# A change to a kernel

A Trainium2 kernel in raw Bass. Each change is traced through the code before it is run; then its result is given, and at the end why.

## The inputs

From the reference program:

~~~python
D_MODEL = 1024
BATCH = 1
SEQ = 512
DEPTH = 2
CHUNK = 64
N_MIXERS = 2
N_SSD_LAYERS = (DEPTH + 1) // 2
N_SWA_LAYERS = DEPTH // 2
EPS = 1e-6
D_FF = 4 * D_MODEL
SSD_HEAD_DIM = 64
SSD_INNER = (3 * D_MODEL) // 2
SSD_HEADS = SSD_INNER // SSD_HEAD_DIM
SSD_GROUPS = 4
SSD_STATE = 128
SSD_CONV = 4
SSD_GN = SSD_GROUPS * SSD_STATE
SSD_CONV_DIM = SSD_INNER + 2 * SSD_GN
SSD_IN = SSD_INNER + SSD_CONV_DIM + SSD_HEADS
SWA_HEAD_DIM = 64
SWA_Q_HEADS = D_MODEL // SWA_HEAD_DIM
SWA_KV_HEADS = 4
SWA_WINDOW = 128
SWA_WINDOW_CHUNKS = SWA_WINDOW // CHUNK
SWA_Q_WIDTH = SWA_Q_HEADS * SWA_HEAD_DIM
SWA_KV_WIDTH = SWA_KV_HEADS * SWA_HEAD_DIM
SWA_IN = SWA_Q_WIDTH + 2 * SWA_KV_WIDTH
MEM_TOKENS = 256
MEM_HEADS = 4
MEM_HEAD_DIM = 128
MEM_WIDTH = MEM_HEADS * MEM_HEAD_DIM
REL_BUCKETS = 32
REL_MAX_DIST = 128
kernel_name = "hybrid_ssd_swa_sink_memxattn_trunk"
~~~

The reference program's inputs, by name, type and shape:

~~~text
x: float32 [1, 512, 1024]
mem: float32 [1, 256, 1024]
ssd_w_in: float32 [1, 1024, 4632]
ssd_conv_w: float32 [1, 4, 2560]
ssd_conv_b: float32 [1, 2560]
ssd_dt_bias: float32 [1, 24]
ssd_A_log: float32 [1, 24]
ssd_D: float32 [1, 24]
ssd_gate_norm: float32 [1, 1536]
ssd_w_out: float32 [1, 2048, 1024]
swa_w_in: float32 [1, 1024, 2048]
swa_sinks: float32 [1, 16]
swa_w_out: float32 [1, 1536, 1024]
rel_bias: float32 [32, 16]
mem_norm: float32 [2, 1024]
w_mem_kv: float32 [2, 1024, 1024]
norm_mix_pre: float32 [2, 1024]
norm_mix_post: float32 [2, 1024]
norm_mlp_pre: float32 [2, 1024]
norm_mlp_post: float32 [2, 1024]
w_up: float32 [2, 1024, 4096]
w_down: float32 [2, 4096, 1024]
~~~

## The kernel

This version passes the check below. Parts that the changes do not touch are left out, as marked.

~~~python
import math
from contextlib import ExitStack
import numpy as np
import concourse.bass as bass
from concourse import mybir
F32 = mybir.dt.float32
F32R = mybir.dt.float32r
ALU = mybir.AluOpType
ACT = mybir.ActivationFunctionType
AX = mybir.AxisListType
P = 128
T, D, FF, M = 512, 1024, 4096, 256
KT, NT, MT = D // P, T // P, M // P
# ... lines 14 to 33 left out
PROD, UP, DOWN = 7, 13, 14
PAIRS, STEPS = 3, 14
# ... lines 36 to 78 left out
M5, M2, M3, M1, M4, M7, M6 = range(PROD)
# ... lines 80 to 88 left out
WEIGHT_SUM = {M2: (0, (5, 11)), M1: (2, (8, 14)), M7: (1, (6, 12)), M6: (3, (10, 16))}
# ... lines 90 to 97 left out
C11, C22, C12, C21 = range(4)
# ... lines 99 to 125 left out
def build(nc, a, out):
    ctx = ExitStack()
    with ctx:
# ... lines 129 to 133 left out
        at = [base]
# ... lines 135 to 151 left out
        after = put("after", [P, P])
# ... lines 153 to 161 left out
        stat = put("stat", [P, 8, 16])
# ... lines 163 to 218 left out
        g_post = put("g_post", [P, D], F32, 8)
# ... lines 220 to 237 left out
        w_sum = put("w_sum", [P, 2, 512], F32, 0)
        o1 = put("o1", [P, 2, 512], F32, 16)
        e_sum = put("e_sum", [P, 2, 512], F32, 20)
        junk1 = put("junk1", [P, D], F32, 24)
# ... lines 242 to 281 left out
        def up_left(r):
# ... lines 283 to 285 left out
            at = (slice(None), slice(4 * kh, 4 * kh + 4), slice(256 * th, 256 * th + 256))
# ... lines 287 to 296 left out
        def halves(t):
            return (o1[:, t, :], o0[:, t, :]) if t < 2 else (o0[:, t, :], e_sum[:, t - 2, :])
# ... lines 299 to 304 left out
        G = [ctx.enter_context(nc.psum_tensor(f"G{i}", [P, 512], F32)) for i in range(4)]
        X = [ctx.enter_context(nc.psum_tensor(f"X{i}", [P, 512], F32)) for i in range(4)]
# ... lines 307 to 316 left out
        BANKS = {M5: (G[0], G[1]), M2: (G[2], G[3]), M3: (G[0], G[1]), M1: (X[0], X[1]), M4: (G[2], G[3]),
# ... lines 318 to 336 left out
        ss0_done, bias0_done, og_done, ss1_done, root_done = (
            sem(n) for n in ("ss0_done", "bias0_done", "og_done", "ss1_done", "root_done"))
        og1_done, h_half, h_done, hs_done, hroot_done = (
            sem(n) for n in ("og1_done", "h_half", "h_done", "hs_done", "hroot_done"))
# ... lines 341 to 366 left out
        prod_tile0 = sem("prod_tile0")
        m5_kept, w_done, c12_kept, e_done, e_full, c21_kept, w_full, late_done = (
            sem(n) for n in ("m5_kept", "w_done", "c12_kept", "e_done", "e_full", "c21_kept", "w_full", "late_done"))
# ... lines 370 to 372 left out
        p_copied, c_made, up_relu = sem("p_copied"), sem("c_made"), sem("up_relu")
# ... lines 374 to 377 left out
        o_sent = sem("o_sent")
        skew = nc.dram_tensor("bias_rows", (QH, CH * REL), F32, kind="Internal").ap()
        cs_rows = nc.dram_tensor("cs_rows", (UNITS, SR * P), F32, kind="Internal").ap()
        tsum = [nc.dram_tensor(f"tsum{i}", (4, FF // 2, 512), F32, kind="Internal").ap() for i in range(2)]
        def product_ready(eng, i, r, t):
            if t == 0:
                eng.wait_ge(prod_tile0, PROD * i + r + 1)
            else:
                eng.wait_ge(panel_done, P_DOWN[i] + 8 * r + 8)
# ... lines 387 to 393 left out
        def _(sp):
            def load(src, blk, q):
                p = 4 * blk + q
                if p < 4 * B_W0 + 2:
                    sp.wait_ge(lo_done, p - 3)
                    if p == 4 * B_MEM + 6:
                        sp.wait_ge(panel_done, 4 * B_Q0 + 4)
                else:
                    sp.wait_ge(lo_done, p - 1)
                sp.dma_start(raw_of(blk, q)[:, :, :], src).then_inc(
# ... lines 404 to 408 left out
            def load_group(g, q):
                if g > 0:
                    sp.wait_ge(lo_done, 4 * B_GRP[g] + q - 3)
                place = raw_of(B_GRP[g], q)
                sp.dma_start(place[:, :, 0:384], cols(SI + 384 * g, 384)[q]).then_inc(raw_in[q], 16)
                sp.dma_start(place[:, :, 384:512], cols(2 * SI + P * g, P)[q]).then_inc(raw_in[q], 16)
            def load_rows(v):
                c = v % NT
                if v == 0:
                    sp.wait_ge(cs_out, 16)
                if v >= 3:
                    sp.wait_ge(s_y, v - 2)
# ... lines 421 to 429 left out
            for t in range(NT):
                sp.dma_start(x_tok[:, t, :], x_of_tile[t]).then_inc(x_in[t], 16)
            for q in range(2):
                load_group(0, q)
            for t in range(MT):
                sp.dma_start(mem_tok[t][:, :], a["mem"][0][P * t:P * t + P, :]).then_inc(mem_in, 16)
# ... lines 436 to 451 left out
            def gains(post, pre, i_post, i_pre):
                sp.dma_start(g_post[:, :], a[post][i_post:i_post + 1, :].to_broadcast([P, D])).then_inc(g_post_in, 16)
                if pre is not None:
                    sp.dma_start(g_pre[:, :], a[pre][i_pre:i_pre + 1, :].to_broadcast([P, D])).then_inc(g_pre_in, 16)
            v = view(a["ssd_w_out"][0], 0, 2)
            x_rows = a["x"][0].rearrange("(t p) d -> t p d", p=P)
            for j in range(2):
                for q in range(8):
                    load(v[q, j], B_W0 + 2 * j + q // 4, q % 4)
                    if (j, q) == (0, 7):
                        sp.wait_ge(y_tr, 12)
                        gains("norm_mix_post", "norm_mlp_pre", 0, 0)
                    elif (j, q) == (1, 3):
                        sp.wait_ge(ma_o, MH)
                        for t in range(NT):
                            sp.dma_start(h[:, t, :], x_rows[t]).then_inc(h_in, 16)
            def right(i, r, q):
                rows = slice(256 * q, 256 * q + 256)
                if r in WEIGHT_SUM:
                    src = tsum[i][WEIGHT_SUM[r][0]][rows, :]
                else:
                    f, j = {M5: (0, 1), M3: (1, 1), M4: (1, 0)}[r]
                    src = a["w_down"][i][2048 * f:2048 * f + 2048, 512 * j:512 * j + 512][rows, :]
                return src.rearrange("(k p) n -> p k n", p=P)
            def mlp(i, blk):
# ... lines 477 to 480 left out
                def block_panel(role, g, q):
                    kh, j = int(role[0]) - 1, 2 + 2 * g + int(role[1]) - 1
                    x = raw_place(role, g, q)
                    sp.dma_start(up_raw[x][:, :, :], up[2 * kh + q, j]).then_inc(ring_in[x % 4], 16)
                for g in range(PAIRS):
                    first = 4 * blk + up_panel(g - 1, 0)
                    if g == 0:
                        sp.wait_ge(panel_done, 4 * blk)
                    for q in range(2):
                        if g > 0:
                            sp.wait_ge(up_sum, 24 * i + 8 * (g - 1) + SUM_IN[P4] + q + 1)
                        block_panel("11", g, q)
                    for role, r in (("12", P7), ("22", P3), ("21", P4)):
                        for q in range(2):
                            if g > 0:
                                sp.wait_ge(lo_done, first + 2 * r + q + 1)
                            elif q == 0 and role != "21":
                                sp.wait_ge(lo_done, 4 * blk + (7 if role == "12" else 8))
                            block_panel(role, g, q)
                for r in range(PROD):
                    if r in WEIGHT_SUM:
                        for x in range(4):
                            sp.wait_ge(sum_in[x], 16 * WEIGHT_SUM[r][1][i])
                    for q in range(8):
                        n = 8 * r + q
                        if n < 4:
                            if n == 2:
                                sp.wait_ge(up_sum, 24 * i + 8 * (PAIRS - 1) + SUM_IN[P4] + 1)
                            else:
                                sp.wait_ge(lo_done, 4 * blk + up_panel(PAIRS - 1, 2 * (P7, P3, P2, P4)[n]) + 1)
                        else:
                            sp.wait_ge(lo_done, P_DOWN[i] + n - 3)
                        if n == 20:
                            sp.wait_ge(panel_done, P_DOWN[i] + 16)
                            sp.wait_ge(h_done, 8 * i + 4)
                            sp.wait_ge(u_tok_done, 8 * i + 4)
# ... lines 517 to 520 left out
                        sp.dma_start(down_raw[n % 4][:, :, :], right(i, r, q)).then_inc(ring_in[n % 4], 16)
            mlp(0, B_F0)
            v = view(a["swa_w_in"][0], QH * CH, 1)
            for q in range(4):
                sp.wait_ge(lo_done, 4 * B_KV + q - 3)
                sp.dma_start(down_raw[q][:, :, :], v[q, 0]).then_inc(ring_in[q], 16)
# ... lines 527 to 531 left out
            for n in range(12):
                load(v[n % 6, n // 6], B_W1 + n // 4, n % 4)
                if n == 7:
                    sp.wait_ge(a_o, NCH)
                    gains("norm_mix_post", "norm_mlp_pre", 1, 1)
            mlp(1, B_F1)
            o = out[0].rearrange("(t p) d -> t p d", p=P)
# ... lines 539 to 547 stand in the diff
            ps.memset(upper[:, :], 1.0).then_inc(pool_step, 1)
            ps.memset(after[:, :], 1.0).then_inc(pool_step, 1)
            ps.wait_ge(pool_step, 3)
            ps.affine_select(out=ident[:, :], in_=ident[:, :], compare_op=ALU.not_equal, fill=1.0,
                             base=0, pattern=[[-1, P]], channel_multiplier=1).then_inc(consts, 1)
# ... lines 553 to 558 left out
            def skip_diagonal(g):
                gh = slice(SR * g, SR * g + SR)
                ps.tensor_tensor(DI[:, :, :], ident[:, :].unsqueeze(1).to_broadcast([P, SR, P]),
                                 bcast[:, 2, gh].unsqueeze(2).to_broadcast([P, SR, P]),
                                 ALU.mult).then_inc(s_di, 1)
            def weight_copy(i, x, r, done):
                rows = slice(512 * r, 512 * r + 512)
                src = a["w_down"][i][0:2048, 0:512] if x < 2 else tsum[i][0 if x == 2 else 2]
                if done:
                    ps.wait_ge(sum_in[r], 16 * done)
                ps.dma_start(tsum[i][x][rows, :], src[rows, :]).then_inc(sum_in[r], 16)
            def weight_add(i, x, f, j, r, done):
                rows = slice(512 * r, 512 * r + 512)
                src = a["w_down"][i][2048 * f:2048 * f + 2048, 512 * j:512 * j + 512][rows, :]
                ps.wait_ge(sum_in[r], 16 * done)
                ps.dma_start(tsum[i][x][rows, :], src, accum_op=ALU.add).then_inc(sum_in[r], 16)
# ... lines 575 to 597 left out
            for v in range(UNITS):
                g, c = divmod(v, NT)
                gh = slice(SR * g, SR * g + SR)
# ... lines 601 to 617 left out
                if c < NT - 1:
# ... lines 619 to 622 left out
                    ps.tensor_tensor(Xdec[n % 2][:, :, :], xtok[v % 2][:, 0:384].rearrange("p (h d) -> p h d", d=HD),
                                     aftdt[:, c, gh].unsqueeze(2).to_broadcast([P, SR, HD]),
                                     ALU.mult).then_inc(s_xdec, 1)
                if 0 < c < NT - 1:
                    ps.wait_ge(s_state, sts(v - 1))
                    ps.wait_ge(s_off, offs(v))
                    ps.tensor_tensor(state[:, :, :], state[:, :, :],
                                     tot[:, c, gh].unsqueeze(2).to_broadcast([P, SR, HD]),
                                     ALU.mult).then_inc(s_decayed, 1)
# ... lines 632 to 636 left out
        def _(act):
# ... lines 638 to 640 left out
            def hi(blk, q):
                if isinstance(blk, int) and 4 * blk + q >= N_PANELS:
                    return
                src = raw_of(blk, q)
# ... lines 645 to 653 left out
                if isinstance(blk, int) and B_MEM <= blk < B_W0:
                    for k in range(2):
                        gain = g_mem[(blk - B_MEM) // 2][:, 2 * q + k:2 * q + k + 1]
                        part = act.activation(whi[q][:, k, :], src[:, k, :], ACT.Copy, scale=gain)
                    part.then_inc(hi_done, 1)
                    return
                act.activation(whi[q][:, :, :], src[:, :, :], ACT.Copy).then_inc(hi_done, 1)
# ... lines 661 to 663 left out
            def token_rms(t, src, junk):
                act.activation(junk, src, ACT.Square, accum_out=tok_rms[:, 0, t:t + 1]).then_inc(tok_sq, 1)
# ... lines 666 to 668 left out
            def u0_hi(k):
                act.wait_ge(tr_ready, k + 1)
                bank = (G + X)[k]
# ... lines 672 to 914 left out
            def first_squares(m, src):
                for t in range(NT):
# ... lines 917 to 919 left out
                        act.wait_ge(ss0_done, 4 * m + t)
                    act.activation((junk1 if m % 2 else junk)[:, 0:512], src(t), ACT.Square,
                                   accum_out=stat[:, 0, 4 * m + t:4 * m + t + 1]).then_inc(ss0_done, 1)
            def norm_out(m, t):
                c = 4 * m + t
# ... lines 925 to 933 stand in the diff
                               accum_out=stat[:, 2, c:c + 1]).then_inc(ss1_done, 1)
                act.wait_ge(ss1_done, c + 1)
                act.wait_ge(bias0_done, m + 1)
                act.activation(stat[:, 3, c:c + 1], stat[:, 2, c:c + 1], ACT.Sqrt, bias=stat[:, 1, c:c + 1],
                               scale=1.0 / D).then_inc(root_done, 1)
            def norm_in(m, t):
                c = 4 * m + t
                act.wait_ge(h_done, c + 1)
                act.activation((junk1 if m % 2 else junk)[:, :], h[:, t, :], ACT.Square,
                               accum_out=stat[:, 5, c:c + 1]).then_inc(hs_done, 1)
                act.wait_ge(hs_done, c + 1)
                act.activation(stat[:, 6, c:c + 1], stat[:, 5, c:c + 1], ACT.Sqrt, bias=eps[:, 0:1],
# ... lines 946 to 952 left out
            def u_copy(i, t):
                act.wait_ge(uhi_ready, U0[2 * i + 2] + 2 * t + 2)
                act.wait_ge(ulo_ready, U0[2 * i + 2] + 2 * t + 2)
                for x in range(2):
                    at = slice(P * t + 64 * x, P * t + 64 * x + 64)
                    cp = act.activation(u_raw[i][:, :, 0:4, at],
# ... lines 959 to 1004 left out
            def mlp(i, f0, blk):
# ... lines 1006 to 1028 left out
                def relu_out(g, c, src):
                    place = up_out(g, c)
                    for t in range(2):
                        at = slice(512 * t, 512 * t + 512)
                        done = act.activation(place[:, at], place[:, at] if src is None else src[t][:, :], ACT.Relu)
                    done.then_inc(up_relu, 1)
                def square_out(g, c):
                    act.wait_ge(up_relu, 12 * i + 4 * g + c + 1)
# ... lines 1037 to 1040 left out
                def up_step(g, k):
# ... lines 1042 to 1059 left out
                    elif k == 2 * P6:
                        up_after(g, 2 * P5 + 1)
                        if g > 0:
                            act.wait_ge(c_made, 2 * (PAIRS * i + g))
# ... lines 1064 to 1073 left out
                    elif k == 2 * P3 + 1:
                        act.wait_ge(c_made, 2 * (PAIRS * i + g) + 2)
# ... lines 1076 to 1085 left out
                def right_hi(n):
                    act.wait_ge(ring_in[n % 4], 16 * (RING_TURNS * i + 2 * PAIRS + n // 4 + 1))
                    act.wait_ge(panel_done, P_DOWN[i] + n - 3)
                    act.activation(whi[n % 4][:, :, :], down_raw[n % 4][:, :, :], ACT.Copy).then_inc(hi_done, 1)
                def left_parts(r, c):
                    if r in SUM_OF:
                        act.wait_ge(left_sum, 16 * i + 4 * SUM_RANK[SUM_OF[r]] + c + 1)
                    else:
                        act.wait_ge(hidsq_done, 24 * i + (16 if r < M3 else 24))
                    if r == M5 and c < 2:
                        act.wait_ge(panel_done, 4 * blk + up_panel(PAIRS - 1, 2 * (P5, P6)[c] + 1) + 1)
# ... lines 1097 to 1118 left out
                for r in range(PROD):
                    for q in range(8):
# ... lines 1121 to 1128 left out
                        if (r, q) == (M2, 0):
                            for t in range(2):
                                product_ready(act, i, M5, t)
                                act.activation(w_sum[:, t, :], BANKS[M5][t][:, :], ACT.Copy).then_inc(m5_kept, 1)
                        elif (r, q) == (M1, 0):
                            for t in range(2):
                                product_ready(act, i, M3, t)
                                act.activation(o1[:, t, :], BANKS[M3][t][:, :], ACT.Copy).then_inc(c12_kept, 1)
                        elif (r, q) == (M7, 0):
                            for t in range(2):
                                product_ready(act, i, M4, t)
                                act.activation(o0[:, 2 + t, :], BANKS[M4][t][:, :], ACT.Copy).then_inc(c21_kept, 1)
# ... lines 1141 to 1244 left out
        def _(dve):
# ... lines 1246 to 1250 left out
            def lo(blk, q):
# ... lines 1252 to 1254 left out
                if isinstance(blk, int) and B_MEM <= blk < B_W0:
                    for k in range(2):
                        gain = g_mem[(blk - B_MEM) // 2][:, 2 * q + k:2 * q + k + 1]
                        part = dve.scalar_tensor_tensor(out=wlo[q][:, k, :], in0=raw_of(blk, q)[:, k, :], scalar=gain,
# ... lines 1259 to 1262 left out
                src = raw_of(blk, q)
# ... lines 1264 to 1268 left out
            def token_norm(t, src, dst):
                dve.wait_ge(tok_root, t + 1)
                link(dve.reciprocal(tok_rms[:, 2, t:t + 1], tok_rms[:, 1, t:t + 1]))
                dve.tensor_scalar(dst, src, tok_rms[:, 2, t:t + 1], None, ALU.mult).then_inc(tok_norm, 1)
            def u0_lo(k):
                dve.wait_ge(uhi_ready, k + 1)
                bank = (G + X)[k]
# ... lines 1276 to 1289 left out
            dve.tensor_scalar(par[:, 92:192], X[2][:, 3 * P:3 * P + 100], 0.5, None, ALU.mult).then_inc(par_done, 1)
            dve.wait_ge(tok_root, NT)
            link(dve.reciprocal(tok_rms[:, 2, NT - 1:NT], tok_rms[:, 1, NT - 1:NT]))
            dve.tensor_scalar(xn[:, NT - 1, 0:P], ident[:, :], tok_rms[:, 2, NT - 1:NT], None,
                              ALU.mult).then_inc(tok_norm, 1)
# ... lines 1295 to 1341 left out
            def maxima(i, B, n):
# ... lines 1343 to 1346 left out
                dve.tensor_scalar(msum[:, 1, j:j + 2], msum[:, 0, j:j + 2], -1.0, None, ALU.mult).then_inc(ma_neg, 1)
# ... lines 1348 to 1354 left out
            def memory_step(i, mp, yh, yl, B, n, next_panel):
# ... lines 1356 to 1361 left out
                dve.tensor_tensor(mp[tp][:, :, :], mp[tp][:, :, :],
                                  msum[:, 3, j:j + 2].unsqueeze(2).to_broadcast([P, 2, M]), ALU.mult).then_inc(ma_p, 1)
# ... lines 1364 to 1369 left out
            def z_out(j, banks):
                for b in banks:
                    dve.wait_ge(z_tanh, 4 * j + b + 1)
                    dve.scalar_tensor_tensor(out=sz[:, b, j, :], in0=tanh[b % 2][:, :], scalar=1.0,
                                             in1=G[b][:, :], op0=ALU.add, op1=ALU.mult).then_inc(bank_free[b], 1)
            def convolve_pair(o, b0, n):
                for b in (b0, b0 + 1):
                    dve.wait_ge(bank_free[b], n + 1)
                for x, w in enumerate((2, 1, 0)):
                    for b in (b0, b0 + 1):
# ... lines 1380 to 1383 left out
                        dve.scalar_tensor_tensor(out=c, in0=xconv[o][:, b, 0:T - (TAPS - 1 - w)],
                                                 scalar=conv_w[:, w, ch:ch + 1], in1=c, op0=ALU.mult,
                                                 op1=ALU.add).then_inc(conv_ready if w == 0 else conv_step, 1)
            def silu_pair(o, b0):
                for b in (b0, b0 + 1):
                    dve.wait_ge(x_tanh, 4 * o + b + 1)
                    dve.scalar_tensor_tensor(out=xconv[o][:, b, :], in0=tanh[b % 2][:, :], scalar=1.0,
                                             in1=conv[b][:, :], op0=ALU.add, op1=ALU.mult).then_inc(xbc_done, 1)
            def unit_masked(v):
# ... lines 1393 to 1395 left out
                dve.tensor_tensor(CBm[:, :], X[2][:, 384:512], upper[:, :], ALU.mult).then_inc(s_cbm, 1)
            def unit_within(v):
# ... lines 1398 to 1409 left out
                dve.tensor_tensor(csrow[v % 3][:, :, :], csrow[v % 3][:, :, :], Kseg[:, :, :],
                                  ALU.mult).then_inc(s_m, 1)
            def unit_state(v):
# ... lines 1413 to 1421 left out
                else:
                    dve.wait_ge(s_decayed, decs(v))
                    dve.tensor_tensor(state[:, :, :], new, state[:, :, :], ALU.add).then_inc(s_state, 1)
            def unit_gate(v):
# ... lines 1426 to 1435 left out
                dve.scalar_tensor_tensor(out=zv, in0=y, scalar=0.5, in1=zv, op0=ALU.mult,
                                         op1=ALU.mult).then_inc(s_gated, 1)
            def gate_scale(g, n=0):
# ... lines 1439 to 1442 left out
                for c in range(NT):
                    v = NT * g + c
                    zv = sz_t[:, c, 384 * g:384 * g + 384]
                    dve.tensor_scalar(zv, zv, gsum[:, 1, v:v + 1], None, ALU.mult).then_inc(gate_done, 1)
# ... lines 1447 to 1451 left out
            def first_steps(blk, q):
                if (blk, q) == (0, 1):
                    dve.wait_ge(dthi_done, 1)
                    dve.tensor_tensor(dtlo, dtw[:, :, :], dthi.bitcast(F32), ALU.subtract).then_inc(dtlo_done, 1)
                    dve.tensor_tensor(pair[:, :], ident[0:2 * SH, 0:SH], ident[0:2 * SH, SH:2 * SH],
                                      ALU.add).then_inc(dtlo_done, 1)
                elif (blk, q) == (1, 0):
                    softplus()
                elif (blk, q) == (1, 3):
                    dve.wait_ge(cs_exp, 1)
                    dve.tensor_tensor(row(R_AFTDT), row(R_AFT), row(R_DT), ALU.mult).then_inc(aftdt_done, 1)
# ... lines 1463 to 1531 left out
                if q == 6:
                    memory_lo(0, ymhi0, ymlo0, BM, MH - 1)
            def first_bias(m):
                dve.wait_ge(ss0_done, 4 * m + 4)
                dve.tensor_scalar(stat[:, 1, 4 * m:4 * m + 4], stat[:, 0, 4 * m:4 * m + 4], 1.0 / D, EPS,
                                  ALU.mult, ALU.add).then_inc(bias0_done, 1)
            def gained(m, t):
                c = 4 * m + t
# ... lines 1540 to 1546 stand in the diff
                    dve.wait_ge(h_done, c - 1)
                dve.tensor_tensor(og[t % 2][:, :], X[t][:, :], g_post[:, 512:1024], ALU.mult).then_inc(og1_done, 1)
            def add_out(m, t):
                c = 4 * m + t
                dve.wait_ge(root_done, c + 1)
                link(dve.reciprocal(stat[:, 4, c:c + 1], stat[:, 3, c:c + 1]))
                if m % 2 == 0:
                    dve.wait_ge(bank_free[t], F_DOWN[m] + 1)
                    lower, upper_half = o0[:, t, :], og[t % 2][:, :]
                else:
                    dve.wait_ge(og_done, 4 * (m // 2) + t + 1)
                    lower, upper_half = (halves(t)[1], halves(t)[0]) if t < 2 else halves(t)
                if m == 0:
                    dve.wait_ge(h_in, 16 * NT)
                if m % 2 and t < 2:
                    dve.wait_ge(og1_done, c + 1)
# ... lines 1563 to 1570 stand in the diff
                link(dve.reciprocal(stat[:, 7, c:c + 1], stat[:, 6, c:c + 1]))
                dve.wait_ge(u_tr, c)
                dve.wait_ge(g_pre_in, 16 * (m + 1))
                dve.wait_ge(h_done, c + 1)
                dve.scalar_tensor_tensor(out=u_tok[:, :], in0=h[:, t, :], scalar=stat[:, 7, c:c + 1], in1=g_pre[:, :],
                                         op0=ALU.mult, op1=ALU.mult).then_inc(u_tok_done, 1)
            def u_lo(m, t):
                for x in range(2):
                    at = (slice(None), slice(None), slice(P * t + 64 * x, P * t + 64 * x + 64))
                    dve.wait_ge(uhi_ready, U0[m + 2] + 2 * t + x + 1)
# ... lines 1581 to 1590 stand in the diff
                    add_out(m, 0)
                    scaled(m, 0)
                    gained(m, 1)
                    add_out(m, 1)
# ... lines 1595 to 1601 stand in the diff
                    u_lo(m, 0)
                lo(nb, 0)
# ... lines 1604 to 1610 stand in the diff
                    lo(nb, 2)
                    add_out(m, 3)
                    lo(nb, 3)
                    scaled(m, 3)
                else:
# ... lines 1616 to 1624 left out
            def out_proj(blk, pan, m, nb):
# ... lines 1626 to 1631 left out
                for t in range(NT):
                    dve.wait_ge(ss0_done, 4 * m + t + 1)
                    dve.tensor_tensor(o0[:, t, :], G[t][:, :], g_post[:, 0:512], ALU.mult).then_inc(bank_free[t], 1)
# ... lines 1635 to 1638 left out
            def mlp(i, f0, blk):
                m = 2 * i + 1
                def half_relu(x, b):
                    bank = (G[2 + b // 2] if x else X[b // 2])[:, 256 * (b % 2):256 * (b % 2) + 256]
                    dve.tensor_scalar(hid[:, x, 0, b, :], bank, 0.0, None,
# ... lines 1644 to 1648 left out
                def s_add(n):
                    u = u_raw[i]
                    a11, a12, a21, a22 = (u[:, kh, 0:4, t] for t in (slice(0, 256), slice(256, 512)) for kh in range(2))
                    s1, s2, s4, s3 = (s_raw[i][y][:, :, :] for y in range(4))
                    out_at, x, y, op = ((s1, a21, a22, ALU.add), (s2, s1, a11, ALU.subtract),
# ... lines 1654 to 1678 left out
                def up_step(g, k):
                    if k == 2 * P2:
                        up_after(g, 2 * P6 + 1)
                        dve.wait_ge(p_copied, 2 * (PAIRS * i + g) + 2)
# ... lines 1683 to 1754 left out
                for g in range(PAIRS):
                    for k in range(STEPS):
                        up_step(g, k)
                for r in range(PROD):
                    for q in range(8):
                        if r == M6 and q < 2:
                            late_half(i, q)
# ... lines 1762 to 1767 left out
                        if (r, q) == (M3, 0):
                            for t in range(2):
                                product_ready(dve, i, M2, t)
                                dve.wait_ge(m5_kept, 2 * i + t + 1)
                                dve.tensor_tensor(w_sum[:, t, :], BANKS[M2][t][:, :], w_sum[:, t, :],
                                                  ALU.add).then_inc(w_done, 1)
                        elif (r, q) == (M1, 0):
                            for t in range(2):
                                dve.wait_ge(c12_kept, 2 * i + t + 1)
                                dve.wait_ge(w_done, 2 * i + t + 1)
                                dve.tensor_tensor(e_sum[:, t, :], BANKS[M3][t][:, :], w_sum[:, t, :],
                                                  ALU.subtract).then_inc(e_done, 1)
                        elif (r, q) == (M4, 0):
# ... lines 1781 to 1787 stand in the diff
                                dve.wait_ge(c21_kept, 2 * i + t + 1)
                                dve.wait_ge(w_done, 2 * i + t + 1)
                                dve.tensor_tensor(w_sum[:, t, :], BANKS[M4][t][:, :], w_sum[:, t, :],
                                                  ALU.subtract).then_inc(w_full, 1)
                        elif (r, q) == (M7, 2):
                            dve.wait_ge(g_post_in, 16 * (m + 1))
                            for t in range(NT):
                                dve.wait_ge(ss0_done, 4 * m + t + 1)
                                first = halves(t)[0]
                                dve.tensor_tensor(first, first, g_post[:, 512:1024] if t < 2 else g_post[:, 0:512],
                                                  ALU.mult).then_inc(og_done, 1)
                            first_bias(m)
                        elif (r, q) in ((M6, 1), (M6, 2)):
# ... lines 1801 to 1807 left out
            def keys(x, b, src, sem_):
                dve.tensor_copy(kT[:, b, 256 * x:256 * x + 256], src[:, 256 * b:256 * b + 256]).then_inc(sem_, 1)
# ... lines 1810 to 1816 left out
            def queries(n, blk, j, b):
                group_ready(dve, n, 4 * blk + 4, b)
                kv = slice(CH * (b // 2), CH * (b // 2) + CH)
                for s in range(2):
                    half = slice(CH * s, CH * s + CH)
# ... lines 1822 to 1828 left out
            for s in range(2):
                half = slice(CH * s, CH * s + CH)
                link(dve.tensor_copy(sinkb[half, 0, :], sink_row[half, :].rearrange("p (r s) -> p r s", s=2)[:, :, s]))
            link(dve.tensor_scalar(sinkb[:, 1, :], sinkb[:, 0, :], -1.0, None, ALU.mult))
            part_lo(1, "K")
            dve.wait_ge(bias_in, 32)
            def w_lo(j):
                hf, t = divmod(j, NCH // 2)
                where = (slice(None), slice(4 * hf, 4 * hf + 4), slice(P * t, P * t + P))
# ... lines 1838 to 1840 left out
            def w_biased(u):
# ... lines 1842 to 1846 left out
                for g in range(2):
                    s = X[g][:, 256 * (u % 2):256 * (u % 2) + 256].rearrange("p (r n) -> p r n", r=2)
                    biased = dve.scalar_tensor_tensor(out=sc[u % 2][:, 2 * g:2 * g + 2, 0:w], in0=s[:, :, 0:w],
                                                      scalar=float(CH) ** -0.5,
                                                      in1=bias[:, 4 * hf + 2 * g:4 * hf + 2 * g + 2, P - w:P],
                                                      op0=ALU.mult, op1=ALU.add)
                biased.then_inc(a_sb, 1)
            def w_maxima(u):
                hf, c = divmod(u, NCH)
                w = P if c > 0 else CH
                cols, heads = slice(4 * u, 4 * u + 4), slice(4 * hf, 4 * hf + 4)
                dve.wait_ge(a_sb, u + 1)
                link(dve.tensor_reduce(satt[:, 0, cols], sc[u % 2][:, :, 0:w], AX.X, ALU.max))
                link(dve.scalar_tensor_tensor(out=satt[:, 1, cols], in0=satt[:, 0, cols], scalar=-1.0,
                                              in1=sinkb[:, 1, heads], op0=ALU.mult, op1=ALU.min))
                dve.tensor_tensor(satt[:, 4, cols], satt[:, 1, cols], sinkb[:, 0, heads], ALU.add).then_inc(a_neg, 1)
            def w_norm(u):
                w = P if u % NCH else CH
                cols = slice(4 * u, 4 * u + 4)
                dve.wait_ge(a_exp, 5 * u + 5)
                link(dve.tensor_tensor(satt[:, 5, cols], satt[:, 2, cols], satt[:, 3, cols], ALU.add))
                link(dve.reciprocal(satt[:, 5, cols], satt[:, 5, cols]))
                dve.tensor_tensor(sc[u % 2][:, :, 0:w], sc[u % 2][:, :, 0:w],
                                  satt[:, 5, cols].unsqueeze(2).to_broadcast([P, 4, w]), ALU.mult).then_inc(a_p, 1)
# ... lines 1871 to 1906 left out
                if todo is not None:
                    ahead(*todo)
            for blk in (B_QB, B_Q1):
                for q in range(4):
                    attention_panel(blk, q)
# ... lines 1912 to 1918 stand in the diff
        def _(pe):
            def gemm(n, blk, panels, form, x_wait, free, q0=0, total=None, after_bank=None, go_on=False,
                     first=False):
                total = total or panels
                for q in range(panels):
# ... lines 1924 to 1929 left out
                    for b in range(4):
                        if q == 0:
                            free(b)
                        for k in range(2):
# ... lines 1934 to 1939 left out
                            for x, (o, st, mv, fresh) in enumerate(todo):
                                if first and (q, b, k, x) == (0, 0, 1, 2):
                                    pe.wait_ge(lo_done, 1)
                                mm = pe.matmul(o, st, mv, start=(kt == 0 and fresh and not go_on),
# ... lines 1944 to 1950 left out
            def bank(f):
                return lambda b: pe.wait_ge(bank_free[b], f)
            def last_panels(n, blk, total, form, x_wait, q0, after):
                for t in range(NT):
                    for x, q in enumerate(range(total - 4, total)):
# ... lines 1956 to 1960 left out
                        for k in range(2):
                            for o, st, mv, fresh in form(t, s, k, 2 * q + k):
# ... lines 1963 to 1969 left out
            def turn_u(m, t, f):
# ... lines 1971 to 1980 left out
                elif t == 1:
                    pe.wait_ge(c21_kept, m + 1)
                    pe.wait_ge(w_full, m + 1)
                elif t == 2:
                    pe.wait_ge(ulo_ready, U0[m + 2] + 2)
                    if m % 2 == 0:
                        pe.wait_ge(u_raw_done, 2 * m + 1)
# ... lines 1988 to 1994 stand in the diff
                        tr = pe.transpose(U_BANK[t][x][:, 64 * k:64 * k + 64], u_tok[half, P * k:P * k + P],
                                          ident[half, half])
                tr.then_inc(u_tr, 1)
            def turn_behind(m, f):
# ... lines 1999 to 2004 left out
            def split(m, n, blk, form, f):
                for half in range(2):
                    for q in range(4):
                        if half == 0:
                            pe.wait_ge(lo_done, 4 * blk + q + 1)
                        if q == 0:
                            pe.wait_ge(ulo_ready, U0[m + 2] + 4 * half + 4)
                            if m % 2 == half:
                                pe.wait_ge(og1_done, 4 * m + 2)
                            elif m % 2 == 0:
                                pe.wait_ge(u_raw_done, 2 * m + 2)
                        for b in range(4):
                            for k in range(2):
                                for o, st, mv, fresh in form(half, b, q, k, 2 * q + k):
                                    mm = pe.matmul(o, st, mv, start=(q == 0 and k == 0 and fresh),
# ... lines 2020 to 2034 left out
            def half_still(half, b, s, k, kt, o=None):
                o = half_bank(half, b) if o is None else o
                cols, toks = slice(P * b, P * b + P), slice(256 * half, 256 * half + 256)
# ... lines 2038 to 2040 left out
            def half_keys_values(half, b, s, k, kt):
# ... lines 2042 to 2044 left out
                rows = slice(P * (2 * half + b - 2), P * (2 * half + b - 2) + P)
# ... lines 2046 to 2048 left out
            def tokens_still(x_of, banks):
                def form(b, s, k, kt):
                    xh, xl = x_of(kt, slice(P * b, P * b + P))
# ... lines 2052 to 2265 left out
            for blk in range(B_W0):
# ... lines 2267 to 2273 left out
                free = bank(blk) if blk > 0 else lambda b: pe.wait_ge(ulo_ready, b + 1)
# ... lines 2275 to 2305 left out
            gemm(N_W0, B_W0, 8, tokens_still(y0_of, G), y0_wait, bank(F_W0), after_bank=y0_behind)
# ... lines 2307 to 2311 left out
            def mlp(i, f0, blk):
# ... lines 2313 to 2319 left out
                def up_product(g, r):
                    hi_u, lo_u = up_left(r)
                    for q in range(2):
# ... lines 2323 to 2325 left out
                        for y in range(4):
                            o = UP_BANKS[r][y // 2][:, 256 * (y % 2):256 * (y % 2) + 256]
                            cols = slice(P * y, P * y + P)
                            for k in range(2):
                                kt, fresh = 2 * q + k, r in (P1, P5) and (q, y % 2, k) == (0, 0, 0)
                                pe.matmul(o, whi[s][:, k, cols], hi_u[:, kt, :], start=fresh, stop=False,
# ... lines 2332 to 2337 left out
                for g in range(PAIRS):
# ... lines 2339 to 2341 left out
                    else:
                        pe.wait_ge(up_relu, 12 * i + 4 * (g - 1) + C11 + 1)
# ... lines 2344 to 2347 left out
                    else:
                        pe.wait_ge(up_relu, 12 * i + 4 * (g - 1) + C12 + 1)
                    up_product(g, P5)
                    pe.wait_ge(p_copied, 2 * (PAIRS * i + g) + 1)
# ... lines 2352 to 2355 left out
                    pe.wait_ge(c_made, 2 * (PAIRS * i + g) + 1)
                    if g == 0:
                        pe.wait_ge(s_lo_done, 4 * i + 4)
                    up_product(g, P7)
                    up_product(g, P3)
                    pe.wait_ge(c_made, 2 * (PAIRS * i + g) + 2)
                    up_product(g, P4)
# ... lines 2363 to 2369 stand in the diff
                                  stop=False, skip_group_check=True)
                        pe.matmul(o, lo_at[:, kt, rows], whi[s][:, k, :], start=False, stop=False,
                                  skip_group_check=True)
                        mm = pe.matmul(o, hi_at[:, kt, rows], wlo[s][:, k, :], start=False,
                                       stop=(q == 7 and k == 1), skip_group_check=True)
# ... lines 2375 to 2389 left out
                pe.wait_ge(up_relu, 12 * i + 4 * (PAIRS - 1) + C21 + 1)
                product(M2, 8)
                pe.wait_ge(m5_kept, 2 * i + 2)
                product(M3, 8)
                pe.wait_ge(half_free, 4 * i + 4)
                product(M1, 8)
                pe.wait_ge(w_done, 2 * i + 2)
                product(M4, 8)
                pe.wait_ge(e_full, 2 * i + 2)
                product(M7, 8)
                pe.wait_ge(ulo_ready, U0[2 * i + 2] + 8)
                product(M6, 4)
                m = 2 * i + 1
                for t in range(2):
                    for q in range(4, 8):
                        if t == 0:
                            operands(M6, q)
                        mm = block_product(M6, t, q)
# ... lines 2408 to 2417 left out
            gemm(N_QA, B_QA, 4, weights_still(u_of), u_wait(U0[3]), bank(F_QA))
            def w_scores(j):
# ... lines 2420 to 2425 left out
                for c in (c0, c0 + 1):
                    w = P if c > 0 else CH
                    for r in range(2):
                        for g in range(2):
                            kv = slice(CH * g, CH * g + CH)
# ... lines 2431 to 2493 left out
            gemm(N_QB, B_QB, 4, weights_still(u_of), u_wait(U0[3]), bank(F_QB), after_bank=attention_behind(B_QB))
            gemm(N_Q1, B_Q1, 4, weights_still(u_of), u_wait(U0[3]), bank(F_Q1), after_bank=attention_behind(B_Q1))
# ... lines 2496 to 2504 left out
            gemm(N_W1, B_W1, 6, tokens_still(y1_of, G), y1_wait, bank(F_W1),
# ... lines 2506 to 2528 left out
~~~

## The check

Each version is built for the chip and then run in the instruction-level simulator with its race detector on. The run must end, and the outputs must be finite and agree with the reference within bounds. A version can fail by a data race, a semaphore race, a deadlock, NaN or inf, wrong values, a read of memory that it has not written, or a refusal by the build. The simulator fills memory that was never written with NaN and refuses most reads of bytes that still belong to an earlier tile. The race detector takes semaphore waits and drains, with what follows from them, as order. Queue order serves between TensorE's matmuls and transposes, except in the row-tile case below; on another engine it does not order a compute instruction's write after an earlier compute instruction's read, whatever the distance. It also counts as data races, when nothing orders them, two engines on one PSUM bank and 32-partition quadrant, reads included; two matmuls from different row tiles of one tiling mode into one bank and quadrant; and two Pool instructions in which different Q7 cores both read or both write the same 16 partitions, the cores being counted from each operand's start partition. A wait on an engine's compute instruction covers its earlier compute instructions. Most reads of SBUF or PSUM bytes last written under another tensor's name are refused, padding included.

## Change 1, to the kernel above

~~~diff
--- before.py
+++ after.py
@@ -539,9 +539,13 @@
             for t in range(NT):
                 sp.wait_ge(h_half, 12 + t + 1)
                 sp.dma_start(o[t][:, 0:512], h[:, t, 0:512]).then_inc(o_sent, 16)
+                if t == NT - 1:
+                    sp.wait_ge(h_half, 12 + NT + 1)
+                    sp.dma_start(o[t][:, 512:768], h[:, t, 512:768]).then_inc(o_sent, 16)
+                at = slice(768 if t == NT - 1 else 512, 1024)
                 sp.wait_ge(h_done, 12 + t + 1)
-                sp.dma_start(o[t][:, 512:1024], h[:, t, 512:1024]).then_inc(o_sent, 16)
-            sp.wait_ge(o_sent, 16 * 2 * NT)
+                sp.dma_start(o[t][:, at], h[:, t, at]).then_inc(o_sent, 16)
+            sp.wait_ge(o_sent, 16 * (2 * NT + 1))
         @block.gpsimd
         def _(ps):
             ps.memset(ident[:, :], 0.0).then_inc(pool_step, 1)
@@ -925,9 +929,12 @@
                 if m % 2 == 0:
                     group_ready(act, N_OUT[m] + 1, E_NORM[m], t)
                     src, scrap = X[t][:, :], junk
+                elif t < 2:
+                    act.wait_ge(late_done, 2 * (m // 2) + t + 1)
+                    src, scrap = halves(t)[1], junk1
                 else:
-                    act.wait_ge(late_done, 4 * (m // 2) + t + 1)
-                    src, scrap = halves(t)[1], junk1
+                    product_ready(act, m // 2, M6, t - 2)
+                    src, scrap = X[t][:, :], junk1
                 if t == 0:
                     act.wait_ge(ss0_done, 4 * m + 4)
                 act.activation(scrap[:, 0:512], src, ACT.Square,
@@ -1540,7 +1547,10 @@
                 dve.wait_ge(ss1_done, c + 1)
                 if m % 2:
                     late = halves(t)[1]
-                    dve.tensor_tensor(late, late, g_post[:, 0:512] if t < 2 else g_post[:, 512:1024],
+                    if t >= 2:
+                        dve.wait_ge(e_full, 2 * (m // 2) + t - 1)
+                    dve.tensor_tensor(late, late if t < 2 else X[t][:, :],
+                                      g_post[:, 0:512] if t < 2 else g_post[:, 512:1024],
                                       ALU.mult).then_inc(og1_done, 1)
                     return
                 if c >= 2:
@@ -1563,8 +1573,13 @@
                 dve.scalar_tensor_tensor(out=h[:, t, 0:512], in0=lower, scalar=stat[:, 4, c:c + 1],
                                          in1=h[:, t, 0:512], op0=ALU.mult, op1=ALU.add).then_inc(h_half, 1)
                 dve.wait_ge(og1_done, c + 1)
-                dve.scalar_tensor_tensor(out=h[:, t, 512:1024], in0=upper_half, scalar=stat[:, 4, c:c + 1],
-                                         in1=h[:, t, 512:1024], op0=ALU.mult, op1=ALU.add).then_inc(h_done, 1)
+                if c == 15:
+                    dve.scalar_tensor_tensor(out=h[:, t, 512:768], in0=upper_half[:, 0:256], scalar=stat[:, 4, c:c + 1],
+                                             in1=h[:, t, 512:768], op0=ALU.mult, op1=ALU.add).then_inc(h_half, 1)
+                at = slice(768 if c == 15 else 512, 1024)
+                dve.scalar_tensor_tensor(out=h[:, t, at], in0=upper_half[:, at.start - 512:512],
+                                         scalar=stat[:, 4, c:c + 1], in1=h[:, t, at], op0=ALU.mult,
+                                         op1=ALU.add).then_inc(h_done, 1)
             def scaled(m, t):
                 c = 4 * m + t
                 dve.wait_ge(hroot_done, c + 1)
@@ -1581,10 +1596,9 @@
                     dve.tensor_tensor(ulo[at], U_BANK[t][x][:, :].rearrange("p (k n) -> p k n", k=KT),
                                       uhi[at].bitcast(F32), ALU.subtract).then_inc(ulo_ready, 1)
             def late_half(i, t):
-                product_ready(dve, i, M7 if t < 2 else M6, t % 2)
-                bank, part = (X[t], w_sum[:, t, :]) if t < 2 else (X[t], e_sum[:, t - 2, :])
-                dve.wait_ge(w_full if t < 2 else e_full, 2 * i + t % 2 + 1)
-                dve.tensor_tensor(halves(t)[1], bank[:, :], part, ALU.add).then_inc(late_done, 1)
+                product_ready(dve, i, M7, t)
+                dve.wait_ge(w_full, 2 * i + t + 1)
+                dve.tensor_tensor(halves(t)[1], X[t][:, :], w_sum[:, t, :], ALU.add).then_inc(late_done, 1)
             def boundary(m, nb):
                 if m % 2 == 0:
                     gained(m, 0)
@@ -1595,7 +1609,6 @@
                 scaled(m, 1)
                 if m % 2:
                     u_lo(m, 0)
-                    late_half(m // 2, 2)
                     gained(m, 2)
                 else:
                     gained(m, 2)
@@ -1604,7 +1617,6 @@
                 u_lo(m, 1)
                 add_out(m, 2)
                 if m % 2:
-                    late_half(m // 2, 3)
                     lo(nb, 1)
                     scaled(m, 2)
                     gained(m, 3)
@@ -1781,7 +1793,8 @@
                             for t in range(2):
                                 product_ready(dve, i, M1, t)
                                 dve.wait_ge(e_done, 2 * i + t + 1)
-                                dve.tensor_tensor(e_sum[:, t, :], BANKS[M1][t][:, :], e_sum[:, t, :],
+                                dve.wait_ge(up_relu, 12 * i + 4 * (PAIRS - 1) + C12 + 1)
+                                dve.tensor_tensor(BANKS[M6][t][:, :], BANKS[M1][t][:, :], e_sum[:, t, :],
                                                   ALU.add).then_inc(e_full, 1)
                         elif (r, q) == (M7, 0):
                             for t in range(2):
@@ -1912,7 +1925,6 @@
             out_proj(B_W1, 6, 2, B_F1)
             mlp(1, F_F1, B_F1)
             for t in range(2, NT):
-                late_half(1, t)
                 gained(3, t)
                 add_out(3, t)
         @block.tensor
@@ -1988,7 +2000,7 @@
                 elif m % 2 == 0:
                     pe.wait_ge(og1_done, 4 * m + 4)
                 else:
-                    pe.wait_ge(late_done, 2 * m + 2)
+                    pe.wait_ge(og1_done, 4 * m + 4)
                 for k in range(KT):
                     for x in range(2):
                         half = slice(64 * x, 64 * x + 64)
@@ -2363,7 +2375,7 @@
                 def block_product(r, t, q):
                     hi_at, lo_at = left(r, q // 2)
                     rows, o = slice(P * t, P * t + P), BANKS[r][t][:, :]
-                    s, fresh = q % 4, r not in (M3, M4, M7)
+                    s, fresh = q % 4, r not in (M3, M4, M7, M6)
                     for k in range(2):
                         kt = 2 * (q % 2) + k
                         pe.matmul(o, hi_at[:, kt, rows], whi[s][:, k, :], start=(fresh and q == 0 and k == 0),
~~~

### Trace

1. Hunks in order.
- H1 (SP): the last output tile is sent in three DMAs; new wait `h_half` ≥ 17, final wait `o_sent` ≥ 144.
- H2 (ACT `norm_out`): odd m; t<2 waits `late_done` ≥ 2(m//2)+t+1; t≥2 waits `product_ready(M6, t-2)` and squares `X[t]` directly.
- H3 (DVE `gained`): odd m, t≥2 waits `e_full`, reads `X[t]`, writes `e_sum[:, t-2]`.
- H4 (DVE `add_out`): c==15 splits the upper half, one more `h_half` increment.
- H5 (`late_half`): keeps only the t<2 form.
- H6, H7, H9: remove `late_half` calls for t=2,3, with their waits on M6 and `e_full`.
- H8 (DVE at (M4,0)): the sum goes to `BANKS[M6][t]` in PSUM instead of `e_sum`; new wait on `up_relu`.
- H10 (PE `turn_u`, t=3, odd m): waits `og1_done` ≥ 4m+4.
- H11 (PE `block_product`): M6 loses `start=True`.

2. Which banks are M6's? The M6 and M7 entries of `BANKS` are left out. The old `late_half` read `X[t]` after `product_ready(M6, t % 2)` for t=2,3, so M6 is (X[2], X[3]). For t<2 it read X[0], X[1] after M7, which are M1's banks; M7 is not fresh and accumulates on M1.

3. H8, legality. Output is fp32 in PSUM, one tensor input from PSUM (X[t]), one from SBUF (`e_sum`). The Trainium skill, PSUM — Partial Sum Buffer, allows 4-byte VectorE writes and one PSUM tensor input. The operands meet both rules.

4. H8 with H11: does M6 add onto the seed? The same page states that VectorE writes neither set nor clear the written-bits, and that a matmul without `first_mm` adds where the bit is set and overwrites where it is clear. So the state left by the last PE user of X[2], X[3] decides.
- `UP_BANKS` is left out. The new wait value 12i+8+C12+1 (11 for i=0, 23 for i=1) names the C12 relu of pair g=2. PE waits on the same relu of pair g-1 before `up_product(g, P5)`, which fits P5 holding those banks.
- In `up_product`, `fresh` holds for P1, P5 at (q, y%2, k)=(0,0,0): y=0 clears bank 0 and writes columns 0:256, y=1 writes 256:512; y=2, 3 do the same in bank 1. Each output has 128 partitions (`cols` spans P). After any up product both banks have all bits set.
- Between the up phase and M6 the products use G[0:2] (M5, M3), G[2:4] (M2, M4), X[0:2] (M1, M7). None clears X[2], X[3].
- One open item: `pe.wait_ge(ulo_ready, U0[2i+2]+8)` before M6 points to earlier transposes of u in some `U_BANK`. Those belong to boundary m=2i, before the up phase, since `up_left` and `s_add` consume u. Up products follow them.
On the printed lines the bits are set and M6 accumulates.

5. The value. Old: e_sum = M3bank − w_sum, then + M1, then late = M6 + e_sum. New: X[2+t] = M1 + e_sum, PE adds M6, late = X[2+t]·g. Same terms; only the fp32 order of addition moves.

6. Seed write against earlier readers of X[2], X[3]. ACT's `relu_out` increments `up_relu` on its last (t=1) activation; the wait at 11 or 23 covers both banks and, as a wait on ACT's instruction, ACT's earlier reads. The relu follows PE's writes. Earlier DVE accesses of these banks: `c_made` steps in the left-out `up_step`, and for i=1 `gained(1, 2..3)`. For the latter, `add_out` has `dve.wait_ge(og1_done, c + 1)`, a DVE wait on that read. For the former, PE waits `c_made` ≥ 2(3i+2)+2 before `up_product(2, P4)`, and the seed waits `product_ready(M1, t)`, a later PE instruction. The chain orders those accesses; other DVE reads in the left-out lines cannot be checked.

7. Seed write against PE. Does PE touch X[2], X[3] while DVE writes? PE runs M4 in G[2:4] then. `pe.wait_ge(e_full, 2 * i + 2)` stands before M7, so both seeds (e_full 1, 2 for i=0; 3, 4 for i=1) precede M7 and M6. That wait also still protects the read of X[0:2] from M7.

8. H2, `late_done` counts. Now two increments per i, from `if r == M6 and q < 2: late_half(i, q)`. m=1: waits 1, 2; m=3: waits 3, 4. Totals reach 4. The other printed user, the PE wait at 2m+2, is replaced by H10. No unreachable value is printed.

9. H2, ACT on X[2], X[3]. t=2: `prod_tile0` ≥ 7i+6+1 = 7, 14. t=3: `panel_done` ≥ P_DOWN[i]+56. These are the values the old DVE wait used. At t=2 PE may still write X[3], another bank. DVE reads X[t] in `gained` only after `dve.wait_ge(ss1_done, c + 1)`, incremented by the ACT square of that bank: c=6, 7, 14, 15. ACT and DVE are never on one bank together.

10. H3, write to `e_sum[:, t-2]` against the seed's read of it on DVE. Wait value 2(m//2)+t−1: m=1: 1, 2; m=3: 3, 4. Each equals the `e_full` count of the instruction that read that slot. The reader in `add_out` uses `halves(t)`, with `dve.wait_ge(og1_done, c + 1)` before the upper half. `e_sum` was written at (M1,0) under its own name, and is rewritten whole here.

11. H10 and deadlock. m=1: `og1_done` ≥ 8 is `gained(1, 3)`, which covers `gained(1, 2)` and, through `ss1_done`, ACT's reads. Does DVE reach it without `turn_u(1, 3)`? Order: `u_lo(m, 1)`, `add_out(m, 2)`, `lo(nb, 1)`, `scaled(m, 2)` (needs `u_tr` ≥ 6, turn t=1), `gained(m, 3)`. The removed `late_half(.., 3)` stood before `lo(nb, 1)`; `lo(nb, 1)` depends on load and `hi`, in left-out lines. `turn_u(1, 3)` needs `u_tok` from `scaled(1, 3)`, which comes after `gained(1, 3)` anyway, so the new wait adds no cycle. `turn_u` t=2 waits `ulo_ready` U0+2; `U_BANK` is left out, and that wait fits reuse of t=0's banks. With odd m, `u_lo(m, 0)` precedes `gained(m, 2)`; t=2's transposes need `scaled(m, 2)`, which follows `gained(m, 2)` and `add_out(m, 2)` with its `og1_done` wait.

12. Later PE users of X[2], X[3]: `split` waits `ulo_ready` U0+8 for half 1, after turn t=3, and `og1_done` ≥ 4m+2; half 0 waits U0+4. `half_bank` is left out. Reads of X[3] now end at `gained(1, 3)`, later than before; a half-0 write to X[3] would have met the old `late_half(.., 3)` equally, since that followed `u_lo(m, 1)` with no wait in `split` on `late_done`.

13. H4 and H1. `h_half` runs 1..16 with c=0..15; the extra instruction gives 17 = 12+4+1. Columns: 512:768 from `upper_half[:, 0:256]`, then 768:1024 from `[:, 256:512]`; other c use `[:, 0:512]`. Writes are disjoint. `h_done` ≥ 16 guards the last DMA. Nine DMAs × 16 = 144, waited on only in full.

14. Weighing. No printed line gives a race, an unmet wait or an illegal operand. The riskiest new access is M6 accumulating on the DVE seed in X[2], X[3]; it is closed in order by `pe.wait_ge(e_full, 2 * i + 2)` and the `up_relu` wait, and in value by the full-bank writes of `up_product`. The remaining risk is wrong values or a race through the unprinted bank tables. The forecast is a pass.

Verdict before the run: it passes the check (chance of passing: 80 in 100).

### Result

The version passed the check. It also gave the right result on a Trainium2 chip.

## Why change 1 passed

A near version failed with a data race:

~~~text
PsumBankConflict: PSUM bank conflict (core 0): DVE READ(X2) and the earlier Activation READ(X2) both use PSUM bank 6, partitions 0-31, and nothing orders them: the earlier instruction is Activation instruction #1099 and engine DVE is only synchronized with Activation instructions through #1098.
Prior Instruction I-3670 : ACT Activation wait:S[prod_tile0]>=14 out=[dt.float32@junk1_199_set:[[1024, 128], [1, 512]], dt.float32@stat_75_set+46:[[128, 128], [1, 1]]] in=[dt.float32@X2_set:[[512, 128], [1, 512]], 0, 1, 0] func=ActivationFunctionType.Square  update:S[ss1_done]++1
[cut]
~~~

From that version to this one:

~~~diff
--- before.py
+++ after.py
@@ -1545,8 +1545,5 @@
             def gained(m, t):
                 c = 4 * m + t
-                if m == 3 and t >= 2:
-                    product_ready(dve, 1, M6, t - 2)
-                else:
-                    dve.wait_ge(ss1_done, c + 1)
+                dve.wait_ge(ss1_done, c + 1)
                 if m % 2:
                     late = halves(t)[1]
~~~

The change moves ScalarE's second square for odd m, t≥2 onto the PSUM bank `X[t]`, and moves VectorE's gain multiply in `gained` onto the same bank. Two engines now read one bank. The check counts that as a race unless a wait orders them, and the Trainium skill, PSUM — Partial Sum Buffer, states that two engines on one bank and quadrant collide on trn2 even when both only read.

The line that orders them is `dve.wait_ge(ss1_done, c + 1)` at the head of `gained`; `ss1_done` is incremented by the square itself.

The near version replaced that wait, for `m == 3 and t >= 2`, by `product_ready(dve, 1, M6, t - 2)`. Both engines then wait on TensorE's product, and no wait orders VectorE's read after the square. The message names the pair: I-3670, the Square on X2 with `prod_tile0` ≥ 14 (7·1+6+1) and `update:S[ss1_done]++1`, accumulating at offset 46 of `stat` (2·16+14, so c=14, m=3, t=2), against a DVE read of X2, with DVE synchronized through #1098 and the square being #1099. Here the wait for `ss1_done` ≥ 15 covers that square.

The other exposed place, M6 without `start=True` adding onto the VectorE seed, is ordered by `pe.wait_ge(e_full, 2 * i + 2)`; the right result on the chip shows that the sum is formed.

The trace in hindsight. The forecast was right. Step 9 decided it, naming `ss1_done` for c=6, 7, 14, 15, though step 14 ranked the seed as riskier. Step 6 lists the earlier DVE readers of X[2], X[3] incompletely: the printed even-m line of `gained` also reads `X[t]`, in `gained(0, 2..3)` for i=0 and `gained(2, 2..3)` for i=1; the same `dve.wait_ge(og1_done, c + 1)` in `add_out` covers those reads. Steps 2, 4, 11 and 12 rested on left-out bank tables; the message confirms X2 for M6, and the chip run settles the written-bits doubt.

To carry over. When a change points two engines' reads at one PSUM bank, check that the second reader waits on a semaphore incremented by the first reader or by a later compute instruction of its engine, or is otherwise ordered after it by waits and drains; a shared wait on the matmul that filled the bank does not order them.
